# Encoder step with adaptive norm, gated LRU and SSD branches, output projection

A Trainium2 kernel in Tile, and a series of changes to it. Each change is traced through the code, then its result is given.

The kernel normalises and modulates 1,024 prompt tokens and 32 sample tokens, stores the result as the high and low parts `hhi` and `hlo`, and projects it with weight units that `fetch_unit` fetches and `split_unit` splits the same way. A first loop over eight tiles runs the SSD branch: `ssd_chain` builds chunk states by scans, `ssd_out` forms `y`, and `ssd_gate` multiplies by `zs`, parks the product in `yz_d` and sums its squares in `ssqs[g]`, from which `group_rstd(g)` writes row g of `rstd_d`. A second loop over eight tiles runs the LRU branch into `y_lru`, and three column blocks then apply `w_out`, the gate, the residual and the final norm. TensorE accumulates in two PSUM tags of four banks, `g` and `main`, which VectorE and ScalarE drain. Tile derives every semaphore wait, and a tile of a full tag waits until the accessors of an earlier tile have finished.

## The inputs

The reference program's inputs, by name, type and shape:

~~~text
x_prompt: float32 [1, 1024, 1024]
x_sample: float32 [1, 32, 1024]
c_prompt: float32 [1, 1024]
c_sample: float32 [1, 1024]
state_lru_conv: float32 [1, 1, 3, 1024]
state_lru_h: float32 [1, 1, 1024]
state_ssd_conv: float32 [1, 1, 3, 1536]
state_ssd: float32 [1, 1, 2, 8, 64, 128]
norm_g: float32 [1, 1024]
w_ada: float32 [1, 1024, 3072]
b_ada: float32 [1, 3072]
w_in: float32 [1, 1024, 4624]
lru_conv_w: float32 [1, 4, 1024]
lru_conv_b: float32 [1, 1024]
lru_w_a: float32 [1, 8, 128, 128]
lru_b_a: float32 [1, 1024]
lru_w_x: float32 [1, 8, 128, 128]
lru_b_x: float32 [1, 1024]
lru_lambda: float32 [1, 1024]
ssd_conv_w: float32 [1, 4, 1536]
ssd_conv_b: float32 [1, 1536]
ssd_dt_bias: float32 [1, 16]
ssd_a_log: float32 [1, 16]
ssd_d: float32 [1, 16]
ssd_norm_g: float32 [1, 1024]
w_out: float32 [1, 2048, 1024]
final_norm_g: float32 [1024]
~~~

## The kernel

This version passes the check below.

~~~python
from contextlib import ExitStack
import concourse.bass as bass
import concourse.tile as tile
from concourse import mybir
from concourse._compat import with_exitstack
from concourse.masks import make_identity
F32 = mybir.dt.float32
F32R = mybir.dt.float32r
AF = mybir.ActivationFunctionType
OP = mybir.AluOpType
D = 1024
T = 1024
TS = 32
KT = 8
Q = 128
NCH = 8
TW = 1060
S0 = 1028
HW = 1058
RAW = TW + 3
EPS = 1e-6
BLK = ((0, 384), (384, 384), (768, 290))
OBLK = ((0, 384), (384, 384), (768, 292))
OW = 384
P_NG, P_BADA, P_LCW, P_LCB = 0, 8, 32, 64
P_BA, P_BX, P_LAM = 72, 80, 88
P_SCW, P_SCB, P_SD, P_SNG, P_FG = 96, 144, 156, 164, 172
P_LH, P_LCS, P_SCS = 180, 188, 212
P_DTB, P_ALOG = 248, 264
NPAR = 280
WARM = 8
@with_exitstack
def encoder_step(ctx: ExitStack, tc: tile.TileContext, a, o):
    nc = tc.nc
    PS = bass.MemoryType.PSUM
    left = tc.using_default_side("left")
    ctx.enter_context(left)
    const = ctx.enter_context(tc.tile_pool(name="const", bufs=1))
    wpool = ctx.enter_context(tc.tile_pool(name="wpool", bufs=2))
    psum = ctx.enter_context(tc.tile_pool(name="psum", bufs=4, space=PS))
    dram = ctx.enter_context(tc.tile_pool(name="dram", bufs=1, space=bass.MemoryType.DRAM))
    dma = nc.sync.dma_start
    def pbank(shape, name, tag="g"):
        return psum.tile(shape, F32, name=name, tag=tag)
    cT = const.tile([128, KT, 2], F32, name="cT")
    par = const.tile([128, NPAR], F32, name="par")
    def pc(base, i=0, n=1):
        return par[:, base + i:base + i + n]
    ident = const.tile([128, 128], F32, name="ident")
    ones = const.tile([128, 160], F32, name="ones")
    eps = const.tile([128, 1], F32, name="eps")
    ge = const.tile([128, 128], F32, name="ge")
    sel = const.tile([4, 2], F32, name="sel")
    def fetch_unit(src):
        raw = wpool.tile([128, KT, 128], F32, name="wraw", tag="wraw", bufs=3)
        dma(raw, src)
        return raw
    def split_unit(raw, pool=None, tag="", eng=nc.vector):
        hi = (pool or wpool).tile([128, KT, 128], F32R, name="whi", tag="whi" + tag, bufs=1 if pool else 3)
        nc.scalar.copy(hi, raw)
        lo = (pool or wpool).tile([128, KT, 128], F32R, name="wlo", tag="wlo" + tag, bufs=1 if pool else 3)
        eng.tensor_sub(lo, raw, hi.bitcast(F32))
        return hi, lo
    def load_unit(src):
        return split_unit(fetch_unit(src))
    sc = const.tile([128, KT, 2], F32, name="sc")
    cst = const.tile([128, KT, 4], F32R, name="cst")
    Acol = const.tile([128, KT, 2], F32, name="Acol")
    gate = const.tile([128, KT, 2], F32, name="gate")
    b1 = const.tile([128, KT], F32, name="b1")
    def ada_split(ps, w):
        for kk in range(KT):
            nc.tensor.matmul(ps, lhsT=cst[:, kk, :], rhs=w[0][:, kk, :], start=(kk == 0), stop=False)
            nc.tensor.matmul(ps, lhsT=cst[:, kk, :], rhs=w[1][:, kk, :], start=False, stop=(kk == KT - 1))
    def ada_columns(row, r, k0, n):
        pcol = pbank([128, n, 2], "ada_c")
        for i in range(n):
            nc.tensor.matmul(pcol[:, i, :], lhsT=row[0:r, (k0 + i) * 128:(k0 + i + 1) * 128], rhs=sel[0:r],
                             start=True, stop=True)
        return pcol
    with tc.using_default_side("right"):
        rpool = ctx.enter_context(tc.tile_pool(name="rpool", bufs=1))
    hpool_cm = tc.tile_pool(name="hpool", bufs=1)
    hpool = hpool_cm.__enter__()
    hhi = hpool.tile([128, KT, HW], F32R, name="hhi")
    hlo = hpool.tile([128, KT, HW], F32R, name="hlo")
    cpool_cm = tc.tile_pool(name="cpool", bufs=1)
    cpool = cpool_cm.__enter__()
    st_cm = tc.tile_pool(name="startup", bufs=1)
    st = st_cm.__enter__()
    xtiles = [(a["x_prompt"][i * 128:(i + 1) * 128, :], 128) for i in range(8)] + [(a["x_sample"], 32)]
    xtok = {}
    xrs = st.tile([128, 9], F32, name="xrs")
    def load_x(i):
        if i < 7:
            xtok[i] = st.tile([128, D], F32, name=f"xtok{i}")
        else:
            xtok[i] = cpool.tile([128, D], F32, name=f"xtok{i}", tag="u", bufs=2)
        dma(xtok[i][0:xtiles[i][1]], xtiles[i][0])
    def stat_x(i):
        r = xtiles[i][1]
        rs = xrs[0:r, i:i + 1]
        junk = cpool.tile([128, D], F32, name="junk", tag="zs", bufs=1)
        nc.scalar.activation(junk[0:r], xtok[i][0:r], AF.Square, accum_out=rs)
        nc.scalar.activation(rs, rs, AF.Sqrt, scale=1.0 / D, bias=eps[0:r])
    def norm_x(i):
        r = xtiles[i][1]
        rs = xrs[0:r, i:i + 1]
        nc.vector.reciprocal(rs, rs)
        nc.vector.tensor_scalar(xtok[i][0:r], xtok[i][0:r], rs, None, op0=OP.mult)
    def h_tile(g, k):
        c0 = BLK[g][0]
        ps = pbank([128, 384], "xT")
        off = 0
        for i in range(3 * g, 3 * g + 3):
            r = xtiles[i][1]
            nc.tensor.transpose(ps[:, off:off + r], xtok[i][0:r, k * 128:(k + 1) * 128], ident[0:r, 0:r])
            off += r
        parts = [(0, off, 0)] if g < 2 else [(0, 256, 0), (256, 288, 1)]
        for (s, e, w) in parts:
            sl = slice(c0 + s, c0 + e)
            nc.scalar.activation(hhi[:, k, sl], ps[:, s:e], AF.Copy, scale=Acol[:, k, w:w + 1])
            nc.vector.scalar_tensor_tensor(hlo[:, k, sl], ps[:, s:e], Acol[:, k, w:w + 1],
                                           hhi[:, k, sl].bitcast(F32), op0=OP.mult, op1=OP.subtract)
    def mm_part(out, w, b, kk):
        hi, lo = w
        c0, n = BLK[b]
        hh = hhi[:, kk, c0:c0 + n]
        hl = hlo[:, kk, c0:c0 + n]
        nc.tensor.matmul(out, lhsT=hi[:, kk, :], rhs=hh, start=(kk == 0), stop=False)
        nc.tensor.matmul(out, lhsT=hi[:, kk, :], rhs=hl, start=False, stop=False)
        nc.tensor.matmul(out, lhsT=lo[:, kk, :], rhs=hh, start=False, stop=(kk == KT - 1))
    def mm_block(out, w, b):
        for kk in range(KT):
            mm_part(out, w, b, kk)
    EV = {0: ((0, 384, 0, 0),), 1: ((0, 384, 384, 0),), 2: ((0, 256, 768, 0), (256, 288, S0, 1))}
    def evacuate(dst, off, func, banks, P, order):
        sb = wpool.tile([128, 2], F32, name="sb", tag="sb", bufs=3)
        nc.vector.tensor_copy(sb[0:P], banks[2][0:P, 288:290])
        for b in order:
            for (s, e, d, w) in EV[b]:
                nc.scalar.activation(dst[0:P, off + d:off + d + e - s], banks[b][0:P, s:e], func,
                                     bias=sb[0:P, w:w + 1])
    def project(w, order=(2, 0, 1), banks=None):
        banks = dict(banks or {})
        for b in order:
            if b not in banks:
                banks[b] = pbank([128, BLK[b][1]], f"pj{b}", tag="main")
                mm_block(banks[b], w, b)
        return banks
    wdt = st.tile([128, KT, 16], F32, name="wdt")
    wd = st.tile([128, KT, 48], F32R, name="wd")
    dtp = st.tile([48, TW], F32, name="dtp")
    dsb = st.tile([48, 2], F32, name="dsb")
    srow = st.tile([4, D], F32, name="srow", tag="srow", bufs=1)
    shift = st.tile([128, KT, 2], F32, name="shift")
    bk_b0, bk_b1 = {}, {}
    def dt_part(pd, b, kk):
        c0, n = BLK[b]
        nc.tensor.matmul(pd, lhsT=wd[:, kk, :], rhs=hhi[:, kk, c0:c0 + n], start=(kk == 0), stop=False)
        nc.tensor.matmul(pd, lhsT=wd[:, kk, :], rhs=hlo[:, kk, c0:c0 + n], start=False, stop=(kk == KT - 1))
    def dt_out(pd, b):
        for (s, e, d, w) in EV[b]:
            nc.scalar.copy(dtp[:, d:d + e - s], pd[:, s:e])
    with tc.manual_schedule():
        dma(cT, a["cT"])
        dma(par, a["par"])
        nc.vector.memset(ones, 1.0)
        make_identity(nc, ident)
        nc.gpsimd.memset(eps, EPS)
        nc.gpsimd.affine_select(out=ge, in_=ones[:, 0:128], pattern=[[1, 128]],
                                compare_op=OP.is_ge, fill=0.0, base=0, channel_multiplier=-1)
        nc.gpsimd.tensor_add(sel, ident[0:4, 0:2], ident[0:4, 2:4])
        warm = pbank([128, 512], "warm", tag="main")
        for i in range(WARM):
            nc.tensor.matmul(warm[:, 0:128], lhsT=ones[:, 0:128], rhs=ones[:, 0:128], start=True, stop=True)
        nc.scalar.activation(sc, cT, AF.Silu)
        nc.vector.tensor_copy(cst[:, :, 0:2], sc)
        nc.vector.tensor_sub(cst[:, :, 2:4], sc, cst[:, :, 0:2].bitcast(F32))
        nc.vector.tensor_scalar(b1, pc(P_BADA, 8, 8), 1.0, None, op0=OP.add)
        def scale_columns(k):
            pcol = ada_columns(srow, 2, k, 4)
            ac = Acol[:, k:k + 4, :]
            nc.vector.tensor_add(ac, pcol, b1[:, k:k + 4, None].to_broadcast([128, 4, 2]))
            nc.vector.tensor_mul(ac, ac, pc(P_NG, k, 4)[:, :, None].to_broadcast([128, 4, 2]))
        for u in range(KT):
            raw = st.tile([128, KT, 128], F32, name="sraw", tag="sraw", bufs=4)
            dma(raw, a["w_ada"][8 + u])
            if u in (2, 5, 7):
                load_x(len(xtok))
            ps = pbank([2, 128], "ada_s")
            for kk in range(KT):
                nc.tensor.matmul(ps, lhsT=sc[:, kk, :], rhs=raw[:, kk, :], start=(kk == 0), stop=(kk == KT - 1))
            nc.vector.tensor_copy(srow[0:2, u * 128:(u + 1) * 128], ps)
            if u in (3, 6):
                stat_x(u // 3 - 1)
                norm_x(u // 3 - 1)
            if u == 5:
                scale_columns(0)
        load_x(3)
        load_x(4)
        dma(wdt, a["w_dt"])
        load_x(5)
        rB0 = fetch_unit(a["w_in"][24])
        for i in range(6, 9):
            load_x(i)
        seq = [a["w_ada"][u] for u in range(5)] + [a["w_in"][25]] + [a["w_ada"][u] for u in range(5, KT)]
        shr = [fetch_unit(seq[q]) for q in range(2)]
        shw, shp = {}, {}
        def sh_fetch():
            if len(shr) < len(seq):
                shr.append(fetch_unit(seq[len(shr)]))
        def sh_split(u):
            q = u if u < 5 else u + 1
            shw[u] = split_unit(shr[q], eng=nc.gpsimd if u % 3 == 0 else nc.vector)
            sh_fetch()
        def sh_mm(u):
            shp[u] = pbank([4, 128], "ada_s")
            ada_split(shp[u], shw.pop(u))
        def sh_row(u):
            nc.vector.tensor_copy(hrow[:, u * 128:(u + 1) * 128], shp.pop(u))
        nc.gpsimd.tensor_copy(wd[:, :, 0:16], wdt)
        nc.gpsimd.tensor_sub(wd[:, :, 16:32], wdt, wdt)
        nc.gpsimd.tensor_sub(wd[:, :, 32:48], wdt, wd[:, :, 0:16].bitcast(F32))
        stat_x(2)
        scale_columns(4)
        norm_x(2)
        pd0 = pbank([48, 384], "pdt0", tag="main")
        stat_x(3)
        for k in range(KT):
            h_tile(0, k)
            if k in (0, 2):
                stat_x(4 + k // 2)
            if k in (0, 1, 3):
                norm_x((3, 4, 0, 5)[k])
            if k == 4:
                wB0 = split_unit(rB0, st, eng=nc.gpsimd)
            if k >= 2:
                dt_part(pd0, 0, k - 2)
        dt_part(pd0, 0, 6)
        dt_part(pd0, 0, 7)
        sh_fetch()
        hrow = st.tile([4, D], F32, name="hrow", tag="srow", bufs=1)
        bk_b0[0] = pbank([128, 384], "pj0", tag="main")
        for k in range(KT):
            h_tile(1, k)
            if k < 3:
                stat_x(6 + k)
                norm_x(6 + k)
            if k == 3:
                dt_out(pd0, 0)
            if k >= 2:
                mm_part(bk_b0[0], wB0, 0, k - 2)
        mm_part(bk_b0[0], wB0, 0, 6)
        mm_part(bk_b0[0], wB0, 0, 7)
        sh_split(0)
        for k in range(KT):
            h_tile(2, k)
            if k == 1:
                sh_split(1)
                pd = pbank([48, 384], "pdt1")
                for kk in range(KT):
                    dt_part(pd, 1, kk)
                bk_b0[1] = pbank([128, 384], "pj1", tag="main")
            if k == 2:
                dt_out(pd, 1)
            if k >= 2:
                mm_part(bk_b0[1], wB0, 1, k - 2)
            if k in (2, 4, 6):
                sh_mm(k // 2 - 1)
                sh_split(k // 2 + 1)
            if k in (4, 6):
                sh_row(k // 2 - 2)
        mm_part(bk_b0[1], wB0, 1, 6)
        sh_mm(3)
        sh_row(2)
        mm_part(bk_b0[1], wB0, 1, 7)
        wB1 = split_unit(shr[5], st, "1")
        sh_fetch()
        sh_mm(4)
        sh_row(3)
        bk_b1[0] = pbank([128, 384], "pj0", tag="main")
        for u in range(5, KT + 2):
            if u < KT:
                sh_split(u)
            if 5 <= u - 1 < KT:
                sh_mm(u - 1)
            if 4 <= u - 2 < KT:
                sh_row(u - 2)
            for kk in range(max(0, 2 * u - 12), 2 * u - 10):
                mm_part(bk_b1[0], wB1, 0, kk)
        pcol = ada_columns(hrow, 4, 0, 8)
        nc.vector.tensor_add(shift, pcol, pc(P_BADA, 0, 8)[:, :, None].to_broadcast([128, 8, 2]))
        nc.vector.tensor_copy(hhi[:, :, 1056:1058], shift)
        nc.vector.tensor_sub(hlo[:, :, 1056:1058], shift, hhi[:, :, 1056:1058].bitcast(F32))
        pd = pbank([48, 290], "pdt2")
        for kk in range(KT):
            dt_part(pd, 2, kk)
        dt_out(pd, 2)
        nc.vector.tensor_copy(dsb, pd[:, 288:290])
        bk_b0[2] = pbank([128, 290], "pj2", tag="main")
        mm_block(bk_b0[2], wB0, 2)
    for (s, e, w) in ((0, T, 0), (S0, TW, 1)):
        nc.vector.tensor_scalar(dtp[:, s:e], dtp[:, s:e], dsb[:, w:w + 1], None, op0=OP.add)
    dtv = const.tile([128, 9, 16], F32, name="dtv")
    nc.gpsimd.memset(dtv, -1.0e4)
    pt = pbank([128, 9, 48], "dtT")
    for c in range(9):
        t0, L = (c * 128, 128) if c < 8 else (S0, TS)
        nc.tensor.transpose(pt[0:L, c, :], dtp[:, t0:t0 + L], ident[0:48, 0:48])
    for (L, c0, n) in ((128, 0, 8), (32, 8, 1)):
        cc = slice(c0, c0 + n)
        nc.vector.tensor_add(dtv[0:L, cc, :], pt[0:L, cc, 0:16], par[0:L, None, P_DTB:P_DTB + 16].to_broadcast([L, n, 16]))
        nc.vector.tensor_add(dtv[0:L, cc, :], dtv[0:L, cc, :], pt[0:L, cc, 32:48])
    dt_tm = const.tile([128, 9, 16], F32, name="dt_tm")
    w_tm = const.tile([128, 9, 16], F32, name="w_tm")
    dec_bc = const.tile([128, 10, 16], F32, name="dec_bc")
    sp8 = const.tile([128, 8], F32, name="sp8")
    sp8n = const.tile([128, 8], F32, name="sp8n")
    sp16n = const.tile([128, 8], F32, name="sp16n")
    dA_d = dram.tile([16, TW], F32, name="dA_d")
    E_d = dram.tile([16, TW], F32, name="E_d")
    cso = const.tile([128, 20, 2, 3], F32, name="cso")
    def to_raw(banks, unit, state, order=(2, 0, 1)):
        raw = cpool.tile([128, RAW], F32, name="raw", tag="raw", bufs=2)
        nc.gpsimd.memset(raw[:, 0:3], 0.0)
        nc.gpsimd.memset(raw[:, 1027:1028], 0.0)
        nc.gpsimd.tensor_copy(raw[:, 1028:1031], state)
        evacuate(raw, 3, AF.Identity, banks, 128, order)
        nc.gpsimd.tensor_copy(cso[:, unit, 0, :], raw[:, 1024:1027])
        nc.gpsimd.tensor_copy(cso[:, unit, 1, :], raw[:, 1060:1063])
        return raw
    def ssd_raw(banks, t, order=(2, 0, 1)):
        return to_raw(banks, 8 + t, par[:, P_SCS + 3 * t:P_SCS + 3 * t + 3], order)
    def lru_raw(banks, t):
        return to_raw(banks, t, par[:, P_LCS + 3 * t:P_LCS + 3 * t + 3])
    def conv(raw, wcol, bcol):
        u = cpool.tile([128, TW], F32, name="u", tag="u", bufs=2)
        nc.scalar.activation(u, raw[:, 3:3 + TW], AF.Identity, scale=wcol(3), bias=bcol)
        for k in range(3):
            nc.vector.scalar_tensor_tensor(u, raw[:, k:k + TW], wcol(k), u, op0=OP.mult, op1=OP.add)
        return u
    def ssd_conv(raw, t):
        return conv(raw, lambda k: pc(P_SCW, 12 * k + t), pc(P_SCB, t))
    ss_cm = tc.tile_pool(name="ssdc", bufs=1)
    st_cm.__exit__(None, None, None)
    scn = ss_cm.__enter__()
    CT = scn.tile([128, 2, TW], F32, name="CT")
    CBm = scn.tile([128, 2, TW], F32, name="CBm")
    B_tm = scn.tile([128, 2, 9, 128], F32, name="B_tm")
    mask = scn.tile([128, TW], F32, name="mask")
    nc.gpsimd.memset(mask, 1.0)
    nc.gpsimd.affine_select(out=mask[:, 0:T], in_=mask[:, 0:T], pattern=[[0, 8], [1, 128]],
                            compare_op=OP.is_gt, fill=0.0, base=0, channel_multiplier=-1)
    nc.gpsimd.affine_select(out=mask[:, S0:TW], in_=mask[:, S0:TW], pattern=[[1, 32]],
                            compare_op=OP.is_gt, fill=0.0, base=0, channel_multiplier=-1)
    nc.gpsimd.memset(CBm[:, :, T:TW], 0.0)
    yz_d = dram.tile([8, 128, TW], F32, name="yz_d")
    tw_cm = tc.tile_pool(name="ssdw", bufs=1)
    tw = tw_cm.__enter__()
    def softplus(buf, out, v, w):
        t1, t2, t3 = (buf[:, i * w:(i + 1) * w] for i in range(3))
        nc.scalar.activation(t1, v, AF.Abs)
        nc.scalar.activation(t1, t1, AF.Exp, scale=-1.0)
        nc.vector.tensor_scalar(t2, t1, 2.0, None, op0=OP.add)
        nc.vector.reciprocal(t2, t2)
        nc.vector.tensor_mul(t1, t1, t2)
        nc.vector.tensor_mul(t2, t1, t1)
        nc.vector.tensor_scalar(t3, t2, 1.0 / 17, 1.0 / 15, op0=OP.mult, op1=OP.add)
        for d in (13, 11, 9, 7, 5, 3, 1):
            nc.vector.tensor_mul(t3, t3, t2)
            nc.vector.tensor_scalar(t3, t3, 1.0 / d, None, op0=OP.add)
        nc.vector.scalar_tensor_tensor(t3, t1, 2.0, t3, op0=OP.mult, op1=OP.mult)
        nc.vector.scalar_tensor_tensor(out, v, 0.0, t3, op0=OP.max, op1=OP.add)
    def dt_chain():
        buf = tw.tile([128, TW], F32, name="dtbuf", tag="y", bufs=1)
        flat = [t.rearrange("p c h -> p (c h)") for t in (dt_tm, w_tm, dtv)]
        softplus(buf, flat[0], flat[2], 144)
        nega = buf[:, 0:16]
        nc.scalar.activation(nega, pc(P_ALOG, 0, 16), AF.Exp)
        nc.vector.tensor_scalar(nega, nega, -1.0, None, op0=OP.mult)
        dA = buf[:, 144:288]
        nc.vector.tensor_mul(dA.rearrange("p (c h) -> p c h", h=16), dt_tm, nega[:, None, :].to_broadcast([128, 9, 16]))
        ps = pbank([128, 2, 144], "cs")
        nc.tensor.matmul(ps[:, 0, :], lhsT=ge, rhs=dA, start=True, stop=True)
        nc.tensor.matmul(ps[:, 1, :], lhsT=ones[:, 0:128], rhs=dA, start=True, stop=True)
        Ee = buf[:, 288:432]
        cs = buf[:, 432:576]
        nc.vector.tensor_copy(cs, ps[:, 0, :])
        nc.scalar.activation(Ee, cs, AF.Exp)
        nc.vector.tensor_sub(cs, ps[:, 1, :], cs)
        nc.scalar.activation(cs, cs, AF.Exp)
        nc.vector.tensor_mul(flat[1], cs, flat[0])
        nc.gpsimd.memset(dec_bc, 0.0)
        nc.scalar.activation(dec_bc[:, 1:8, :].rearrange("p c h -> p (c h)"), ps[:, 1, 16:128], AF.Exp)
        nc.scalar.activation(dec_bc[:, 9, :], ps[:, 1, 128:144], AF.Exp)
        rows = tw.tile([128, TW], F32, name="dtrows", tag="E", bufs=1)
        nc.gpsimd.memset(rows[:, 0:328], 0.0)
        for i, (t, dst) in enumerate(((dA, dA_d), (Ee, E_d))):
            o0 = 164 * i
            pt = pbank([128, 160], "dtT2")
            nc.tensor.transpose(pt[:, 0:128], t[:, 0:128], ident)
            nc.tensor.transpose(pt[0:16, 128:160], t[0:32, 128:144], ident[0:32, 0:32])
            nc.vector.tensor_copy(rows[:, o0:o0 + 128], pt[:, 0:128])
            nc.vector.tensor_copy(rows[0:16, o0 + 132:o0 + 164], pt[0:16, 128:160])
            for c in range(NCH):
                dma(dst[:, c * 128:(c + 1) * 128], rows[c * 16:(c + 1) * 16, o0:o0 + 128])
            dma(dst[:, T:TW], rows[0:16, o0 + 128:o0 + 164])
        lamn = tw.tile([128, 32], F32, name="lamn", tag="lamn", bufs=1)
        nc.vector.tensor_scalar(lamn[:, 0:8], pc(P_LAM, 0, 8), -1.0, None, op0=OP.mult)
        softplus(lamn[:, 8:32], sp8, lamn[:, 0:8], 8)
        nc.vector.tensor_scalar(sp8, sp8, 8.0, None, op0=OP.mult)
        nc.vector.tensor_scalar(sp8n, sp8, -1.0, None, op0=OP.mult)
        nc.vector.tensor_scalar(sp16n, sp8, -2.0, None, op0=OP.mult)
    def chunk_cols(c):
        return (c * Q, Q) if c < NCH else (S0, TS)
    BT = {}
    def b_post(g, banks, order):
        u = ssd_conv(ssd_raw(banks, 8 + g, order), 8 + g)
        bt = tw.tile([128, TW], F32, name="bt", tag="M", bufs=2)
        nc.scalar.activation(bt, u, AF.Silu)
        BT[g] = bt
        for cs_ in (range(0, 4), range(4, 8), range(8, 9)):
            n = len(cs_)
            pt = pbank([128, n, 128], "bT")
            for i, c in enumerate(cs_):
                c0, L = chunk_cols(c)
                nc.tensor.transpose(pt[0:L, i, :], bt[:, c0:c0 + L], ident)
            nc.scalar.copy(B_tm[0:L, g, cs_[0]:cs_[0] + n, :], pt[0:L])
    def c_post(g, banks):
        u = ssd_conv(ssd_raw(banks, 10 + g), 10 + g)
        nc.scalar.activation(CT[:, g, :], u, AF.Silu)
        for cs_ in (range(0, 4), range(4, 8), range(8, 9)):
            n = len(cs_)
            L = chunk_cols(cs_[0])[1]
            pt = pbank([128, n, L], "cb")
            for i, c in enumerate(cs_):
                c0, L = chunk_cols(c)
                nc.tensor.matmul(pt[0:L, i, :], lhsT=BT[g][:, c0:c0 + L], rhs=CT[:, g, c0:c0 + L],
                                 start=True, stop=True)
            c0 = chunk_cols(cs_[0])[0]
            dst = CBm[0:L, g, c0:c0 + n * L].rearrange("p (c l) -> p c l", l=L)
            nc.vector.tensor_mul(dst, pt[0:L], ge[0:L, None, 0:L].to_broadcast([L, n, L]))
    b_post(0, bk_b0, (0, 1, 2))
    b_post(1, project(wB1, (2, 0, 1), bk_b1), (0, 2, 1))
    dt_chain()
    for g in range(2):
        w = load_unit(a["w_in"][26 + g])
        c_post(g, project(w))
    ssqs = {}
    batches = (range(0, 4), range(4, 8), range(8, 9))
    def ssd_chain(j, bx):
        g = j // 4
        E = tw.tile([128, TW], F32, name="E", tag="E", bufs=1)
        for h in range(2):
            dma(E[64 * h:64 * h + 64, :], E_d[2 * j + h:2 * j + h + 1, :].to_broadcast([64, TW]))
        st0 = tw.tile([128, 128], F32, name="st0", tag="st0", bufs=2)
        dma(st0, a["s_ssd"][j])
        Ms = []
        for h in range(2):
            M = tw.tile([128, TW], F32, name="M", tag="M", bufs=2)
            dma(M, dA_d[2 * j + h:2 * j + h + 1, :].to_broadcast([128, TW]))
            nc.vector.tensor_tensor_scan(M, M, mask, 0.0, op0=OP.add, op1=OP.mult)
            nc.scalar.activation(M, M, AF.Exp)
            nc.vector.tensor_mul(M, M, CBm[:, g, :])
            Ms.append(M)
        xs = ssd_conv(bx, j)
        nc.scalar.activation(xs, xs, AF.Silu)
        xdt = tw.tile([128, 9, 2, 64], F32, name="xdt", tag="xdt", bufs=1)
        xw = tw.tile([128, 9, 2, 64], F32, name="xw", tag="xw", bufs=1)
        dS = tw.tile([128, 128, 10], F32, name="dS", tag="dS", bufs=1)
        dk = tw.tile([128, 128, 10], F32, name="dk", tag="dk", bufs=1)
        nc.gpsimd.tensor_copy(dS[:, :, 8], st0)
        nc.scalar.copy(dk.rearrange("p (h q) c -> p h q c", h=2),
                       dec_bc[:, :, 2 * j:2 * j + 2].rearrange("p c h -> p h c")[:, :, None, :]
                       .to_broadcast([128, 2, 64, 10]))
        for cs_ in batches:
            n = len(cs_)
            c0 = cs_[0]
            pt = pbank([128, n, 2, 64], "xsT")
            for i, c in enumerate(cs_):
                t0, L = chunk_cols(c)
                nc.tensor.transpose(pt[0:L, i].rearrange("p h q -> p (h q)"), xs[:, t0:t0 + L], ident)
            for (dst, tab) in ((xdt, dt_tm), (xw, w_tm)):
                nc.vector.tensor_mul(dst[0:L, c0:c0 + n], pt[0:L],
                                     tab[0:L, c0:c0 + n, 2 * j:2 * j + 2, None].to_broadcast([L, n, 2, 64]))
            pd = pbank([128, n, 128], "dS")
            for i, c in enumerate(cs_):
                nc.tensor.matmul(pd[:, i, :], lhsT=B_tm[0:L, g, c, :],
                                 rhs=xw[0:L, c].rearrange("p h q -> p (h q)"), start=True, stop=True)
            e0 = c0 if c0 < 8 else 9
            nc.scalar.copy(dS[:, :, e0:e0 + n].rearrange("p q c -> p c q"), pd)
        stt = dS
        nc.vector.tensor_tensor_scan(stt.rearrange("p q c -> p (q c)"), dk.rearrange("p q c -> p (q c)"),
                                     dS.rearrange("p q c -> p (q c)"), 0.0, op0=OP.mult, op1=OP.add)
        sfin = tw.tile([128, 2, 128], F32, name="sfin", tag="sfin", bufs=2)
        nc.gpsimd.tensor_copy(sfin[:, 0, :], stt[:, :, 7])
        nc.gpsimd.tensor_copy(sfin[:, 1, :], stt[:, :, 9])
        dma(o["new_ssd"][j], sfin)
        return xs, xdt, stt, Ms, E
    def ssd_out(j, xs, xdt, stt, Ms, E):
        g = j // 4
        y = tw.tile([128, TW], F32, name="y", tag="y", bufs=1)
        nc.gpsimd.memset(y[:, T:S0], 0.0)
        for cs_ in batches:
            t0, L = chunk_cols(cs_[0])
            n = len(cs_)
            yd = pbank([128, n, L], "yd")
            for i, c in enumerate(cs_):
                c0, L = chunk_cols(c)
                for h in range(2):
                    nc.tensor.matmul(yd[64 * h:64 * h + 64, i, :], lhsT=xdt[0:L, c, h, :],
                                     rhs=Ms[h][0:L, c0:c0 + L], start=True, stop=True)
            sl = slice(t0, t0 + n * L)
            nc.vector.scalar_tensor_tensor(y[:, sl], xs[:, sl], pc(P_SD, j), yd.rearrange("p c l -> p (c l)"),
                                           op0=OP.mult, op1=OP.add)
            prev = [c for c in cs_ if c > 0]
            yo = pbank([128, len(prev), L], "yo")
            for i, c in enumerate(prev):
                c0, L = chunk_cols(c)
                e = c - 1 if c < 8 else 8
                nc.tensor.matmul(yo[:, i, :], lhsT=stt[:, :, e], rhs=CT[:, g, c0:c0 + L], start=True, stop=True)
            sl = slice(chunk_cols(prev[0])[0], t0 + n * L)
            yf = yo.rearrange("p c l -> p (c l)")
            nc.vector.tensor_mul(yf, yf, E[:, sl])
            nc.vector.tensor_add(y[:, sl], y[:, sl], yf)
        return y
    def ssd_z(bz):
        zs = cpool.tile([128, TW], F32, name="zs", tag="zs", bufs=1)
        nc.gpsimd.memset(zs[:, T:S0], 0.0)
        evacuate(zs, 0, AF.Silu, bz, 128, (2, 0, 1))
        return zs
    def ssd_gate(j, y, zs):
        g = j // 4
        nc.vector.tensor_mul(y, y, zs)
        dma(yz_d[j], y)
        if j % 4 == 0:
            ssqs[g] = rpool.tile([128, TW], F32, name="ssq", tag="ssq", bufs=1)
            nc.scalar.activation(ssqs[g], y, AF.Square)
        else:
            nc.scalar.activation(zs, y, AF.Square)
            nc.vector.tensor_add(ssqs[g], ssqs[g], zs)
    rstd_d = dram.tile([2, TW], F32, name="rstd_d")
    def group_rstd(g):
        r1 = cpool.tile([1, TW], F32, name="r1", tag="zs", bufs=1)
        for (c0, n) in OBLK:
            ps = pbank([1, n], "gs")
            nc.tensor.matmul(ps, lhsT=ones[:, 0:1], rhs=ssqs[g][:, c0:c0 + n], start=True, stop=True)
            nc.scalar.activation(r1[:, c0:c0 + n], ps, AF.Sqrt, scale=1.0 / 512, bias=eps[0:1])
        s1 = dram.tile([1, TW], F32, name=f"std_d{g}")
        dma(s1, r1)
        q = cpool.tile([106, 10], F32, name="q10", tag="q10", bufs=1)
        dma(q, s1.rearrange("u (p f) -> (u p) f", f=10))
        nc.vector.reciprocal(q, q)
        dma(rstd_d[g:g + 1, :].rearrange("u (p f) -> (u p) f", f=10), q)
    gate_rows = {}
    def gate_row(k):
        ps = pbank([4, 128], "ada_s")
        ada_split(ps, load_unit(a["w_ada"][16 + k]))
        gate_rows[k] = wpool.tile([4, 128], F32, name="ada_row", tag="ada_row", bufs=2)
        nc.vector.tensor_copy(gate_rows[k], ps)
    def gate_column(k):
        pcol = ada_columns(gate_rows.pop(k), 4, 0, 1)
        nc.vector.tensor_scalar(gate[:, k, :], pcol[:, 0, :], pc(P_BADA, 16 + k), None, op0=OP.add)
    bx = ssd_raw(project(load_unit(a["w_in"][16])), 0)
    for j in range(8):
        parts = ssd_chain(j, bx)
        if j == 5:
            group_rstd(0)
        if j:
            ssd_gate(j - 1, y, zs)
        y = ssd_out(j, *parts)
        if j:
            gate_column(j - 1)
        bx = project(load_unit(a["w_in"][17 + j if j < 7 else 0]))
        bx = ssd_raw(bx, j + 1) if j < 7 else lru_raw(bx, 0)
        zs = ssd_z(project(load_unit(a["w_in"][28 + j])))
        gate_row(j)
    ssd_gate(7, y, zs)
    tw_cm.__exit__(None, None, None)
    ss_cm.__exit__(None, None, None)
    with tc.using_default_side("right"):
        ypool = ctx.enter_context(tc.tile_pool(name="ypool", bufs=1))
        y_lru = ypool.tile([128, KT, TW], F32, name="y_lru")
    nh = const.tile([128, 2, 8], F32, name="nh")
    lr_cm = tc.tile_pool(name="lru", bufs=1)
    lr = lr_cm.__enter__()
    LB = ((0, 354), (354, 354), (708, 352))
    def lru_chain(j, bx):
        wg = lr.tile([128, 256], F32, name="wg", tag="wg", bufs=1)
        dma(wg, a["w_gates"][j])
        gh = lr.tile([128, 256], F32R, name="gh", tag="gh", bufs=1)
        nc.scalar.copy(gh, wg)
        gl = lr.tile([128, 256], F32R, name="gl", tag="gl", bufs=1)
        nc.vector.tensor_sub(gl, wg, gh.bitcast(F32))
        u = conv(bx, lambda k: pc(P_LCW, 8 * k + j), pc(P_LCB, j))
        uh = lr.tile([128, TW], F32R, name="uh", tag="uh")
        nc.scalar.copy(uh, u)
        ul = lr.tile([128, TW], F32R, name="ul", tag="ul")
        nc.vector.tensor_sub(ul, u, uh.bitcast(F32))
        r = lr.tile([128, TW], F32, name="r", tag="r")
        ig = lr.tile([128, TW], F32, name="ig", tag="ig")
        for (w0, dst, bcol) in ((0, r, pc(P_BA, j)), (128, ig, pc(P_BX, j))):
            for (c0, n) in LB:
                ps = pbank([128, n], "gt")
                nc.tensor.matmul(ps, lhsT=gh[:, w0:w0 + 128], rhs=uh[:, c0:c0 + n], start=True, stop=False)
                nc.tensor.matmul(ps, lhsT=gh[:, w0:w0 + 128], rhs=ul[:, c0:c0 + n], start=False, stop=False)
                nc.tensor.matmul(ps, lhsT=gl[:, w0:w0 + 128], rhs=uh[:, c0:c0 + n], start=False, stop=True)
                nc.scalar.activation(dst[:, c0:c0 + n], ps, AF.Sigmoid, bias=bcol)
        at = lr.tile([128, TW], F32, name="at", tag="at")
        nc.scalar.activation(at, r, AF.Exp, scale=sp8n[:, j:j + 1])
        a2 = lr.tile([128, TW], F32, name="a2", tag="a2")
        nc.scalar.activation(a2, r, AF.Exp, scale=sp16n[:, j:j + 1])
        nc.scalar.activation(r, r, AF.Tanh, scale=sp8[:, j:j + 1])
        nc.vector.scalar_tensor_tensor(r, a2, 1.0, r, op0=OP.add, op1=OP.mult)
        nc.scalar.activation(r, r, AF.Sqrt)
        nc.vector.memset(r[:, 0:1], 1.0)
        nc.vector.tensor_mul(ig, ig, u)
        nc.vector.tensor_mul(ig, ig, r)
        h = lr.tile([128, TW], F32, name="h", tag="h")
        nc.vector.tensor_tensor_scan(h[:, 0:S0], at[:, 0:S0], ig[:, 0:S0], 0.0, op0=OP.mult, op1=OP.add)
        nc.vector.tensor_tensor_scan(h[:, S0:TW], at[:, S0:TW], ig[:, S0:TW], pc(P_LH, j),
                                     op0=OP.mult, op1=OP.add)
        nc.gpsimd.tensor_copy(nh[:, 0, j:j + 1], h[:, 1023:1024])
        nc.gpsimd.tensor_copy(nh[:, 1, j:j + 1], h[:, 1059:1060])
        return h
    for j in range(8):
        h = lru_chain(j, bx)
        if j == 1:
            group_rstd(1)
            gate_column(7)
        if j < 7:
            bx = lru_raw(project(load_unit(a["w_in"][j + 1])), j + 1)
        bg = project(load_unit(a["w_in"][8 + j]))
        yj = y_lru[:, j, :]
        nc.gpsimd.memset(yj[:, T:S0], 0.0)
        evacuate(yj, 0, AF.Silu, bg, 128, (2, 0, 1))
        nc.vector.tensor_mul(yj, yj, h)
    dma(o["new_conv"], cso)
    dma(o["new_h"], nh)
    lr_cm.__exit__(None, None, None)
    cpool_cm.__exit__(None, None, None)
    hpool_cm.__exit__(None, None, None)
    opa = ctx.enter_context(tc.tile_pool(name="opa", bufs=1))
    op = ctx.enter_context(tc.tile_pool(name="outp", bufs=1))
    for bi, (c0, n) in enumerate(OBLK):
        yh, yl = ((opa if bi % 2 == 0 else op).tile([128, 16, OW], F32R, name=f"y{i}", tag=f"y{i}") for i in "hl")
        rb = (ypool if bi == 0 else op).tile([128, 2, OW], F32, name="rb", tag="rb", bufs=1)
        for g in range(2):
            dma(rb[:, g, 0:n], rstd_d[g:g + 1, c0:c0 + n].to_broadcast([128, n]))
        for k in list(range(8, 16)) + list(range(8)):
            if k >= 8:
                src = ypool.tile([128, OW], F32, name="yz", tag="yz", bufs=2)[:, 0:n]
                dma(src, yz_d[k - 8, :, c0:c0 + n])
                nc.vector.scalar_tensor_tensor(src, src, pc(P_SNG, k - 8), rb[:, (k - 8) // 4, 0:n],
                                               op0=OP.mult, op1=OP.mult)
            else:
                src = y_lru[:, k, c0:c0 + n]
            nc.scalar.copy(yh[:, k, 0:n], src)
            eng = nc.gpsimd if bi == 0 and k < 7 else nc.vector
            eng.tensor_sub(yl[:, k, 0:n], src, yh[:, k, 0:n].bitcast(F32))
        ot = op.tile([128, KT, OW], F32, name="ot", tag="ot", bufs=1)
        scr = rpool.tile([128, TW], F32, name="scr", tag="ssq", bufs=1)
        acc = scr[:, 0:OW]
        rs = scr[:, OW:2 * OW]
        def out_mm(ps, w, half, ks):
            for kk in ks:
                k = half * 8 + kk
                first = half == 1 and kk == 0
                last = half == 0 and kk == KT - 1
                nc.tensor.matmul(ps, lhsT=w[0][:, kk, :], rhs=yh[:, k, 0:n], start=first, stop=False)
                nc.tensor.matmul(ps, lhsT=w[0][:, kk, :], rhs=yl[:, k, 0:n], start=False, stop=False)
                nc.tensor.matmul(ps, lhsT=w[1][:, kk, :], rhs=yh[:, k, 0:n], start=False, stop=last)
        def out_post(d, ps):
            xr = op.tile([128, OW], F32, name="xr", tag="xr", bufs=2)
            dma(xr[:, 0:n], a["xT"][d * 128:(d + 1) * 128, c0:c0 + n])
            m = min(n, S0 - c0)
            nc.vector.scalar_tensor_tensor(ot[:, d, 0:m], ps[:, 0:m], gate[:, d, 0:1], xr[:, 0:m],
                                           op0=OP.mult, op1=OP.add)
            if m < n:
                nc.vector.scalar_tensor_tensor(ot[:, d, m:n], ps[:, m:n], gate[:, d, 1:2], xr[:, m:n],
                                               op0=OP.mult, op1=OP.add)
            if d == 0:
                nc.scalar.activation(acc[:, 0:n], ot[:, d, 0:n], AF.Square)
            else:
                sq = op.tile([128, OW], F32, name="osq", tag="osq", bufs=1)
                nc.scalar.activation(sq[:, 0:n], ot[:, d, 0:n], AF.Square)
                nc.vector.tensor_add(acc[:, 0:n], acc[:, 0:n], sq[:, 0:n])
        d0 = 0
        if bi == 0:
            pss = [pbank([128, n], "mix", tag="main") for d in range(2)]
            for d in range(2):
                out_mm(pss[d], load_unit(a["w_out"][d, 1]), 1, range(KT))
            ws = []
            for d in range(2):
                ws.append(load_unit(a["w_out"][d, 0]))
                out_mm(pss[d], ws[d], 0, range(KT - 1))
            for d in range(2):
                out_mm(pss[d], ws[d], 0, (KT - 1,))
                out_post(d, pss[d])
            d0 = 2
        for d in range(d0, KT):
            ps = pbank([128, n], "mix", tag="main")
            for half in (1, 0):
                out_mm(ps, load_unit(a["w_out"][d, half]), half, range(KT))
            out_post(d, ps)
        ps = pbank([128, n], "fs")
        nc.tensor.matmul(ps, lhsT=ones[:, 0:128], rhs=acc[:, 0:n], start=True, stop=True)
        nc.scalar.activation(rs[:, 0:n], ps, AF.Sqrt, scale=1.0 / D, bias=eps)
        nc.vector.reciprocal(rs[:, 0:n], rs[:, 0:n])
        for d in range(KT):
            nc.vector.scalar_tensor_tensor(ot[:, d, 0:n], ot[:, d, 0:n], pc(P_FG, d), rs[:, 0:n],
                                           op0=OP.mult, op1=OP.mult)
            dma(o["yT"][d * 128:(d + 1) * 128, c0:c0 + n], ot[:, d, 0:n])
def _lay_out(i):
    import numpy as np
    f = {k: np.asarray(v) for k, v in i.items()}
    a = {}
    def cols(v):
        return v.reshape(-1, 128).T
    def units(w):
        k, n = w.shape
        return w.reshape(k // 1024, 8, 128, n // 128, 128).transpose(3, 0, 2, 1, 4)
    a["cT"] = np.stack([f["c_prompt"][0].reshape(8, 128).T, f["c_sample"][0].reshape(8, 128).T], axis=-1)
    a["par"] = np.concatenate(
        [cols(f["norm_g"][0]), cols(f["b_ada"][0])]
        + [cols(f["lru_conv_w"][0, k]) for k in range(4)]
        + [cols(f[n][0]) for n in ("lru_conv_b", "lru_b_a", "lru_b_x", "lru_lambda")]
        + [cols(f["ssd_conv_w"][0, k]) for k in range(4)]
        + [cols(f["ssd_conv_b"][0]), cols(np.repeat(f["ssd_d"][0], 64)), cols(f["ssd_norm_g"][0]),
           cols(f["final_norm_g"]), cols(f["state_lru_h"][0, 0])]
        + [f["state_lru_conv"][0, 0].reshape(3, 8, 128).transpose(2, 1, 0).reshape(128, 24),
           f["state_ssd_conv"][0, 0].reshape(3, 12, 128).transpose(2, 1, 0).reshape(128, 36),
           np.tile(f["ssd_dt_bias"], (128, 1)), np.tile(f["ssd_a_log"], (128, 1))], axis=1)
    a["x_prompt"] = f["x_prompt"][0]
    a["x_sample"] = f["x_sample"][0]
    xT = np.zeros((1024, TW), f["x_prompt"].dtype)
    xT[:, 0:T] = f["x_prompt"][0].T
    xT[:, S0:TW] = f["x_sample"][0].T
    a["xT"] = xT
    a["w_ada"] = units(f["w_ada"][0])[:, 0]
    a["w_in"] = units(f["w_in"][0][:, 0:4608])[:, 0]
    a["w_dt"] = f["w_in"][0][:, 4608:4624].reshape(8, 128, 16).transpose(1, 0, 2)
    a["w_out"] = units(f["w_out"][0])
    a["w_gates"] = np.concatenate([f["lru_w_a"][0], f["lru_w_x"][0]], axis=-1)
    a["s_ssd"] = f["state_ssd"][0, 0].reshape(8, 128, 128).transpose(0, 2, 1)
    return {k: np.ascontiguousarray(v) for k, v in a.items()}
_OUTS = {"yT": (1024, TW), "new_ssd": (8, 128, 2, 128), "new_conv": (128, 20, 2, 3), "new_h": (128, 2, 8)}
def _unpack(r):
    import numpy as np
    yT, ns, ncv, nh = r["yT"], r["new_ssd"], r["new_conv"], r["new_h"]
    def c(v):
        return np.ascontiguousarray(v)
    out = [c(yT[:, 0:T].T)[None], c(yT[:, S0:TW].T)[None]]
    for s in range(2):
        lc = ncv[:, 0:8, s, :].transpose(2, 1, 0).reshape(1, 1, 3, 1024)
        lh = nh[:, s, :].T.reshape(1, 1, 1024)
        sc = ncv[:, 8:20, s, :].transpose(2, 1, 0).reshape(1, 1, 3, 1536)
        sn = ns[:, :, s, :].transpose(0, 2, 1).reshape(1, 1, 2, 8, 64, 128)
        out += [c(lc), c(lh), c(sc), c(sn)]
    return tuple(out)
def kernel(**inputs):
    import numpy as _np
    import concourse.bacc as _bacc
    import concourse.tile as _tile
    from concourse import mybir as _mybir
    from concourse.bass_utils import run_bass_kernel_spmd as _run
    nc = _bacc.Bacc("TRN2", target_bir_lowering=False, num_devices=1)
    arrays, a, o = {}, {}, {}
    for name, v in _lay_out(inputs).items():
        arrays[f"in_{name}_dram"] = v
        a[name] = nc.dram_tensor(f"in_{name}_dram", v.shape, _mybir.dt.from_np(v.dtype), kind="ExternalInput").ap()
    for name, shape in _OUTS.items():
        o[name] = nc.dram_tensor(f"out_{name}_dram", shape, F32, kind="ExternalOutput").ap()
    with _tile.TileContext(nc) as tc:
        encoder_step(tc, a, o)
    r = _run(nc, [arrays], core_ids=[0])
    return _unpack({name: _np.asarray(r.results[0][f"out_{name}_dram"]) for name in _OUTS})
~~~

## The check

Each version is built for the chip and then run in the instruction-level simulator with its race detector on. The run must end, and the outputs must be finite and agree with the reference within bounds. A version can fail by a data race (a PSUM bank conflict among them), a semaphore race, a deadlock, NaN or inf, wrong values, a read of memory that it has not written, or a refusal by the build. The simulator fills memory that was never written with NaN and refuses most reads of bytes that still belong to an earlier tile. Tile gives a tile its slot at its first write; tiles of one tag take their slots in the order in which the code first writes them, while other ready work may be reordered; a deadlock over slots is found when the kernel is built.

## Change 1, to the kernel above

~~~diff
--- before.py
+++ after.py
@@ -659,10 +659,10 @@
             nc.scalar.copy(yh[:, k, 0:n], src)
             eng = nc.gpsimd if bi == 0 and k < 7 else nc.vector
             eng.tensor_sub(yl[:, k, 0:n], src, yh[:, k, 0:n].bitcast(F32))
-        ot = op.tile([128, KT, OW], F32, name="ot", tag="ot", bufs=1)
+        ot = op.tile([128, KT, 400], F32, name="ot", tag="ot", bufs=1)
         scr = rpool.tile([128, TW], F32, name="scr", tag="ssq", bufs=1)
-        acc = scr[:, 0:OW]
-        rs = scr[:, OW:2 * OW]
+        acc = scr[:, 0:400]
+        rs = scr[:, 400:800]
         def out_mm(ps, w, half, ks):
             for kk in ks:
                 k = half * 8 + kk
@@ -672,7 +672,7 @@
                 nc.tensor.matmul(ps, lhsT=w[0][:, kk, :], rhs=yl[:, k, 0:n], start=False, stop=False)
                 nc.tensor.matmul(ps, lhsT=w[1][:, kk, :], rhs=yh[:, k, 0:n], start=False, stop=last)
         def out_post(d, ps):
-            xr = op.tile([128, OW], F32, name="xr", tag="xr", bufs=2)
+            xr = op.tile([128, 400], F32, name="xr", tag="xr", bufs=3)
             dma(xr[:, 0:n], a["xT"][d * 128:(d + 1) * 128, c0:c0 + n])
             m = min(n, S0 - c0)
             nc.vector.scalar_tensor_tensor(ot[:, d, 0:m], ps[:, 0:m], gate[:, d, 0:1], xr[:, 0:m],
@@ -683,7 +683,7 @@
             if d == 0:
                 nc.scalar.activation(acc[:, 0:n], ot[:, d, 0:n], AF.Square)
             else:
-                sq = op.tile([128, OW], F32, name="osq", tag="osq", bufs=1)
+                sq = op.tile([128, 400], F32, name="osq", tag="osq", bufs=2)
                 nc.scalar.activation(sq[:, 0:n], ot[:, d, 0:n], AF.Square)
                 nc.vector.tensor_add(acc[:, 0:n], acc[:, 0:n], sq[:, 0:n])
         d0 = 0
~~~

The change makes `ot`, `xr`, `osq` and the `acc` and `rs` slices of `scr` 400 columns wide, and gives `xr` three buffers and `osq` two. Two things are to be checked: whether `op` at its new size fits in a partition beside `opa`, `ypool`, `wpool`, `rpool` and `const`, and whether `acc` and `rs` stay disjoint inside `scr` and hold the `n` columns of every block.

At the output blocks, `const` holds 6,272 bytes per partition, `wpool` 37,984, `rpool` 4,256, `ypool` 40,064 and `opa` 49,152, each tile rounded up to 32 bytes. In `op`, the second block's `yh` and `yl` take 49,152 and `rb` 3,072. The new sizes are 8 × 1,600 = 12,800 for `ot`, 3 × 1,600 = 4,800 for `xr` and 2 × 1,600 = 3,200 for `osq`, so `op` needs 73,024. The sum is 210,752 bytes. The Trainium skill's SBUF page leaves about 208 KiB, so the pools fit with about 2,100 to spare.

`scr` has `TW` = 1,060 columns. `acc` is columns 0 to 399 and `rs` is 400 to 799, so they are disjoint and inside the tile. `OBLK` gives n = 384, 384 and 292, all below 400. Every access of `acc`, `rs`, `xr`, `sq` and `ot` is cut to `0:n`, or to `0:m` and `m:n`; in the last block m is 260. The DMA or compute write covers those same columns first, so the extra columns are never read.

Verdict: it passes the check.

Result: the version passed the check.

## Change 2, to the kernel above

~~~diff
--- before.py
+++ after.py
@@ -683,7 +683,7 @@
             if d == 0:
                 nc.scalar.activation(acc[:, 0:n], ot[:, d, 0:n], AF.Square)
             else:
-                sq = op.tile([128, OW], F32, name="osq", tag="osq", bufs=1)
+                sq = op.tile([128, 400], F32, name="osq", tag="osq", bufs=2)
                 nc.scalar.activation(sq[:, 0:n], ot[:, d, 0:n], AF.Square)
                 nc.vector.tensor_add(acc[:, 0:n], acc[:, 0:n], sq[:, 0:n])
         d0 = 0
~~~

The change widens the scratch tile `sq` of `out_post` from `OW` to 400 columns and gives its tag `osq` two buffers instead of one. Two things are to be checked: whether `op` with the larger `osq` still fits in a partition beside the other open pools, and whether each `tensor_add` into `acc` reads only columns of `sq` that the `Square` of the same `d` wrote.

A 400-column fp32 row is 1,600 bytes, so `osq` grows from 1,536 bytes to 2 × 1,600 = 3,200. Beside it `op` holds 49,152 for the second block's `yh` and `yl`, 3,072 for `rb`, 12,288 for `ot` and 3,072 for `xr`: 70,784 in all. The other open pools are `const` with 6,272, `wpool` with 37,984, `rpool` with 4,256, `ypool` with 40,064 and `opa` with 49,152. The total is 208,512 bytes per partition. The Trainium skill's SBUF page leaves about 208 KiB, so about 4,300 remain.

For d from 1 to 7, `nc.scalar.activation(sq[:, 0:n], ot[:, d, 0:n], AF.Square)` writes n columns, and `nc.vector.tensor_add(acc[:, 0:n], acc[:, 0:n], sq[:, 0:n])` reads the same n of the same tile. With n at 384, 384 and 292, columns n to 399 are never touched. With two slots, the third `sq` waits for the first one's `tensor_add`. The additions stay in sequence through `acc`, which each reads and writes.

Verdict: it passes the check.

Result: the version passed the check.

## Change 3, to the kernel above

~~~diff
--- before.py
+++ after.py
@@ -565,8 +565,6 @@
     bx = ssd_raw(project(load_unit(a["w_in"][16])), 0)
     for j in range(8):
         parts = ssd_chain(j, bx)
-        if j == 5:
-            group_rstd(0)
         if j:
             ssd_gate(j - 1, y, zs)
         y = ssd_out(j, *parts)
~~~

The change removes the call of `group_rstd(0)` at `j == 5` from the SSD loop and leaves the call of `group_rstd(1)` in the LRU loop. Two things are to be checked: whether row 0 of `rstd_d` is written before the output blocks load it into `rb`, and whether the `ssq` slot still passes correctly from `ssqs[0]` to `ssqs[1]`.

`rstd_d` has two rows, and its writer is the last line of `group_rstd`, `dma(rstd_d[g:g + 1, :].rearrange("u (p f) -> (u p) f", f=10), q)`, one row per call. The calls that remain come to one, `group_rstd(1)` at `j == 1` of the LRU loop, which fills row 1. The first output block loads both rows with `dma(rb[:, g, 0:n], rstd_d[g:g + 1, c0:c0 + n].to_broadcast([128, n]))`. At g = 0 this reads columns 0 to 383 of row 0, which still hold the simulator's NaN fill.

For `ssq`, the last access of `ssqs[0]` is now `nc.vector.tensor_add(ssqs[g], ssqs[g], zs)` in the gate of tile 3, run at j = 4. The slot is free before the Square of tile 4's gate takes it for `ssqs[1]`, so that handover holds.

The unwritten row scales k = 8 to 11 through `rb[:, (k - 8) // 4, 0:n]`. On a chip, leftover HBM contents would scale those four SSD tiles, so the fault is a real one there too.

Verdict: it produces NaN or inf.

Result: the version produced NaN or inf.

~~~text
NonfiniteError: rstd_d_1320 has 49152 nan elements, 100%
~~~
